# A change to a kernel

A Trainium2 kernel in raw Bass. Each change is traced through the code before it is run; then its result is given, and at the end why.

## The inputs

From the reference program:

~~~python
D_MODEL = 2048
BATCH = 1
SEQ = 256
DEPTH = 1
MEM_LEN = 256
RWKV_HEADS = 16
RWKV_HEAD_DIM = 64
RWKV_WIDTH = RWKV_HEADS * RWKV_HEAD_DIM
ATT_Q_HEADS = 16
ATT_KV_HEADS = 4
ATT_HEAD_DIM = 64
ATT_WIDTH = ATT_Q_HEADS * ATT_HEAD_DIM
ATT_KV_WIDTH = ATT_KV_HEADS * ATT_HEAD_DIM
MIX_WIDTH = RWKV_WIDTH + ATT_WIDTH
WINDOW = 128
BLOCK = 128
DECAY_RANK = 96
ICLR_RANK = 96
VRES_RANK = 64
GATE_RANK = 256
GN_EPS = 64e-5
RWKV_COLS = 3 * RWKV_WIDTH + 2 * DECAY_RANK + 2 * ICLR_RANK + GATE_RANK
IN_COLS = RWKV_COLS + ATT_WIDTH + 2 * ATT_KV_WIDTH
N_BUCKETS = 32
MAX_DISTANCE = 128
XATT_HEADS = 4
XATT_HEAD_DIM = 128
XATT_WIDTH = XATT_HEADS * XATT_HEAD_DIM
N_GROUPS = 4
EXPERTS_PER_GROUP = 8
TOP_K = 2
D_EXPERT = 512
EPS = 1e-6
NEG_INF = -1e30
kernel_name = "hymba_rwkv7_swa_hmoe_encoder"
~~~

The reference program's inputs, by name, type and shape:

~~~text
x: float32 [1, 256, 2048]
mem: float32 [1, 256, 2048]
w_in: float32 [1, 2048, 5248]
shift_prev: float32 [1, 3712]
shift_next: float32 [1, 3712]
decay_w0: float32 [1, 2, 1024]
decay_w2: float32 [1, 2, 96, 1024]
iclr_a0: float32 [1, 2, 1024]
iclr_a2: float32 [1, 2, 96, 1024]
gate_w2: float32 [1, 256, 1024]
vres_v0: float32 [0, 1024]
vres_w1: float32 [0, 1024, 64]
vres_w2: float32 [0, 64, 1024]
k_k: float32 [1, 1024]
k_a: float32 [1, 1024]
r_k: float32 [1, 1024]
ln_x_gain: float32 [1, 1024]
ln_x_bias: float32 [1, 1024]
att_sink: float32 [1, 16]
att_out_gain: float32 [1, 1024]
rel_bias_table: float32 [32, 16]
w_out: float32 [1, 2048, 2048]
norm_mix: float32 [1, 2048]
norm_xatt: float32 [1, 2048]
mem_norm: float32 [1, 2048]
xatt_wq: float32 [1, 2048, 512]
xatt_wk: float32 [1, 2048, 512]
xatt_wv: float32 [1, 2048, 512]
xatt_wo: float32 [1, 512, 2048]
norm_moe: float32 [1, 2048]
router_coarse_w: float32 [1, 2048, 4]
router_coarse_b: float32 [1, 4]
router_fine_w: float32 [1, 2048, 32]
router_fine_b: float32 [1, 4, 8]
expert_w_gate: float32 [1, 4, 8, 2048, 512]
expert_w_up: float32 [1, 4, 8, 2048, 512]
expert_w_down: float32 [1, 4, 8, 512, 2048]
final_norm: float32 [2048]
~~~

## The kernel

This version passes the check below. Parts that the changes do not touch are left out, as marked.

~~~python
import math
from contextlib import ExitStack
import numpy as np
import concourse.bass as bass
from concourse import mybir
F32 = mybir.dt.float32
I32 = mybir.dt.int32
ALU = mybir.AluOpType
ACT = mybir.ActivationFunctionType
AX = mybir.AxisListType
ds = bass.ds
P = 128
D, T, TB = 2048, 256, 2
KD = D // P
C = 1024
CT = C // P
# ... lines 17 to 20 left out
BAND = 3 * P
# ... lines 22 to 30 left out
NCST = 1225
# ... lines 32 to 36 left out
def constants():
    c = np.zeros((P, NCST), np.float32)
# ... lines 39 to 50 left out
    for b in range(TB):
# ... lines 52 to 61 left out
    return {"cst": c, "bucket": onehot, "band": np.ascontiguousarray(band)}
class Chain:
    def __init__(self, eng, sem):
        self.eng, self.sem, self.base, self.n = eng, sem, 0, 0
    def add(self, ins):
        ins.then_inc(self.sem, 1)
        self.n += 1
    def sync(self):
        self.eng.wait_ge(self.sem, self.base + self.n)
    def link(self, ins):
        self.add(ins)
        self.sync()
    def enter(self, i, per):
        self.before = self.base + self.n
# ... lines 76 to 83 left out
def encoder(nc, a, out):
    with ExitStack() as ctx:
# ... lines 86 to 92 left out
        tokA = sb("tokA", [P, TB, D])
# ... lines 94 to 99 left out
        cst = sb("cst_sb", [P, NCST])
# ... lines 101 to 106 left out
        ident = cst[:, ID:ID + P]
        tokB = sw[:].rearrange("p z c t -> p z (c t)")
        ringf = ring[:].rearrange("p s n -> p (s n)")
        tokAf = tokA[:].rearrange("p b d -> p (b d)")
# ... lines 111 to 113 left out
        def slot_d(s):
            return ring[:, s, :].rearrange("p (k n) -> p k n", n=D)
        lw = rkvf[:, 0:3 * C].rearrange("p (j c) -> p j c", j=3)
# ... lines 117 to 126 left out
        bias = late[:, 0:4 * BAND].rearrange("p (i e j) -> p i e j", i=2, e=2)
# ... lines 128 to 173 left out
        M_S1, M_S2 = (rest[:, 24 * T + C * n:24 * T + C * n + C].rearrange("p (k t) -> p k t", t=P) for n in range(2))
# ... lines 175 to 180 left out
        wr = cst[:, BO:BO + KD * NR].rearrange("p (k n) -> p k n", k=KD)
        rb = cst[:, BO + 576:BO + 576 + NR]
        gain_moe = cst[:, BO + 612:BO + 612 + KD]
# ... lines 184 to 196 left out
        sqp = st[:, 40:48]
# ... lines 198 to 201 left out
        def fin_part(b, h, n):
            o = D // 2 * n + F * h
            return tokA[:, b, o:o + F]
        idle = gg[:, 0:2, :].rearrange("p c t -> p (c t)")
        wrel = nc.dram_tensor("wrel", (AH, 512), F32)
        h_dram = nc.dram_tensor("h_dram", (T, D), F32)
# ... lines 208 to 213 left out
        RC = 3 * C
        RA = RC + 640
        stream = [(w_in[:, :, RC:RC + 384], 384), (w_in[:, :, RC + 384:RC + 640], 256), (w_in[:, :, RA + C:RA + C + F], F)]
# ... lines 217 to 220 left out
        stream += [(a["xatt_wo"].rearrange("(k p) n -> p k n", p=P), D)]
# ... lines 222 to 230 left out
        names = """x_in0 x_in1 first_std first_hn part0 part1 part2 cst_in par_in par_in_pool lora_in rel_in wrel_out bias_in0 bias_in1 x2_in mem_in gain_in route_in
        gathered h_out landed_b up_rest dn_lo dn_hi out_done zeroed prm_tr prm_ok dve_chain dve_chain2 act_chain
        sq_done ln_done std_done rw_nrm rw_vare rw_std hn_done hn_tr hn_ev_a hn_ev_v tile_mm tile_ev tile_sh lora_act
# ... lines 234 to 238 left out
        m_gate m_sil m_up m_hg m_tr m_xe m_htr m_hT m_dn m_ya m_yv r_oht r_ohtok r_vals r_pick fin_a row_sum comb added w_part gate_rest fin_o pool_step""".split()
        S = {n: sem(n) for n in names}
# ... lines 241 to 257 left out
        def turn_of(quad, m):
            return m if isinstance(quad, int) and quad == 0 and m < 4 else m - 1
        def ahead_of(k):
            k0, home = [x for x in AHEAD if x[0] <= k][-1]
            return home[:, F * (k - k0):F * (k - k0) + F]
        def in_k(p):
            return PLACE[p % 4].rearrange("p (k n) -> p k n", n=F)
        def in_d(p):
# ... lines 266 to 271 stand in the diff
            def by(v, n):
                return v.rearrange("(r n) -> r n", n=n)
            todo = [(0, r, by(a[name], P)) for r, name in ((P_MIX, "norm_mix"), (P_XATT, "norm_xatt"), (P_MEM, "mem_norm"), (P_MOE, "norm_moe"))]
            for r, name in ((P_SP, "shift_prev"), (P_SN, "shift_next")):
                todo += [(0, r, by(a[name][0:RC], P)), (2, (r - P_SP) // (P_SN - P_SP), by(a[name][RC:RC + 4 * DR], 4 * DR)),
                         (0, r + 27, by(a[name][RC + 4 * DR:RC + 640], P))]
            todo += [(1, r - P, a[name].rearrange("z (r n) -> (z r) n", n=P)) for r, name in ((P_W0, "decay_w0"), (P_A0, "iclr_a0"))]
            todo += [(1, r - P, by(a[name], P)) for r, name in ((P_KK, "k_k"), (P_KA, "k_a"), (P_RK, "r_k"), (P_LG, "ln_x_gain"),
                                                               (P_LB, "ln_x_bias"), (P_AG, "att_out_gain"))]
            eng.wait_ge(S["zeroed"], 1)
            for i, r, src in todo[part::3]:
                dst = plow[r:r + 1] if i == 2 else praw[r:r + src.shape[0], i, 0:src.shape[1]]
                eng.dma_start(dst, src).then_inc(S[done], 16)
        @block.sync
# ... lines 286 to 292 stand in the diff
                src, w = stream[n]
                dst = slot_d(s) if w == D else slot_k(s, w)
# ... lines 295 to 300 stand in the diff
                    sp.wait_ge(S["prm_tr"], 1)
                if n == 12:
                    sp.wait_ge(S["rw_yp"], CT)
                if n in (3, 4):
                    for j in range(4):
                        d = dst[:, :, P * j:P * j + P].rearrange("p k (e n) -> p k e n", e=2)
                        v = src.rearrange("p k (e j n) -> p k e j n", e=2, j=4)[:, :, :, j, :]
                        for e in range(2):
                            sp.dma_start(d[:, :, e], v[:, :, e]).then_inc(landed[s], 16)
                elif n == 0:
                    for q in range(4):
                        k = slice(4 * q, 4 * q + 4)
# ... lines 313 to 327 left out
            def gate_up_halves(p, name, e):
                for h, done in ((0, HALF_SEM[p % 4]), (1, PLACE_SEM[p % 4])):
                    c = slice(SLOT // 2 * h, SLOT // 2 * h + SLOT // 2)
                    sp.dma_start(PLACE[p % 4][:, c], columns(name, e)[:, c]).then_inc(done, 16)
            def down_columns(p, e):
                v = a["wd"][e].rearrange("(h p c) n -> p h c n", h=2, p=P)
                for n, done in ((0, HALF_SEM[p % 4]), (1, PLACE_SEM[p % 4])):
                    c = slice(D // 2 * n, D // 2 * n + D // 2)
                    for h in range(2):
                        sp.dma_start(in_d(p)[:, 2 * h:2 * h + 2, c], v[:, h, :, c]).then_inc(done, 16)
            def quad(q, j0, begins=False, ends=False):
# ... lines 339 to 351 left out
                if ends:
                    sp.wait_ge(S["m_gate"], j0 + 5)
                    sp.dma_start(gain_fin, bass.AP(tensor=a["final_norm"].tensor, offset=0, ap=[[0, P], [1, D]])).then_inc(S["gain_in"], 16)
# ... lines 355 to 363 left out
            for q in range(4):
# ... lines 365 to 367 left out
                if q == 3:
                    sp.wait_ge(S["xs_tr"], XH)
                    put_ahead(2)
                    for b in range(TB):
                        sp.wait_ge(S["r_rows"], 7 + b)
                        sp.dma_start(hv[:, b], tokB[:, b]).then_inc(S["h_out"], 16)
# ... lines 374 to 389 left out
            for k in range(4):
# ... lines 391 to 394 left out
                c = slice(4 * F * k, 4 * F * k + 4 * F)
                sp.dma_start(PLACE[1][:, c], columns("wg", 2)[:, c]).then_inc(S["gate_rest"] if k < 3 else PLACE_SEM[1], 16)
            for n in range(2):
                c = slice(D // 2 * n, D // 2 * n + D // 2)
                src = a["wu"][2].rearrange("(p k r) n -> p k (r n)", p=P, r=D // F)
# ... lines 400 to 403 left out
            for n in range(2):
                c = slice(D // 2 * n, D // 2 * n + D // 2)
                src = a["wg"][3].rearrange("(p k r) n -> p k (r n)", p=P, r=D // F)
# ... lines 407 to 422 left out
            for b in range(TB):
                for n, done in ((0, "fin_a"), (1, "fin_o")):
                    q = slice(D // 2 * n, D // 2 * n + D // 2)
                    sp.wait_ge(S[done], 2 * b + 2)
                    sp.dma_start(ov[:, b, q], tokA[:, b, q]).then_inc(S["out_done"], 16)
            sp.wait_ge(S["out_done"], 16 * 4)
        @block.gpsimd
        def _(pool):
# ... lines 431 to 438 left out
            pool.wait_ge(S["hn_done"], 1)
# ... lines 440 to 447 left out
            for jq in range(8):
# ... lines 449 to 451 left out
                pool.dma_start(bias[:, jq % 2], toep).then_inc(S[f"bias_in{jq % 2}"], 16)
# ... lines 453 to 455 left out
            eye = cst[:, IC:IC + CH].unsqueeze(1).broadcast_to([P, 2, CH])
            for n in range(4 * CT):
                pool.wait_ge(S["rw_mask"], n + 1)
                pool.tensor_tensor(PRN[1][:, n % 4, :, 1, :], GB[:, n % 4, :, 0, :], eye, ALU.add).then_inc(S["rw_plus"], 1)
                if n % 4 == 3:
                    for b in range(TB):
# ... lines 462 to 476 left out
            pool.dma_start(tokA[:], a["x"].rearrange("(b p) d -> p b d", p=P)).then_inc(S["x2_in"], 16)
            pool.dma_start(memtok, a["mem"].rearrange("(b p) d -> p b d", p=P)).then_inc(S["mem_in"], 16)
# ... lines 479 to 482 left out
            pool.dma_start(rb[:, 0:NG], bass.AP(tensor=a["bc"].tensor, offset=0, ap=[[0, P], [1, NG]])).then_inc(S["route_in"], 16)
            pool.dma_start(rb[:, NG:NR], bass.AP(tensor=a["bf"].tensor, offset=0, ap=[[0, P], [1, NE]])).then_inc(S["route_in"], 16)
            for n in range(8):
                q, b = n // 2, n % 2
                pool.wait_ge(S["xw_add"], n + 1)
                pool.tensor_copy(tokB[:, b, :].rearrange("p (k q) -> p k q", k=KD)[:, :, 32 * q:32 * q + 32],
                                 tokA[:, b, F * q:F * q + F].rearrange("p (q k) -> p k q", k=KD)).then_inc(S["r_rows"], 1)
            pool.wait_ge(S["r_mm"], 1)
            pool.memset(xg, 0.0).then_inc(S["zeroed"], 1)
            pool.wait_ge(S["zeroed"], 5)
            pool.wait_ge(S["h_out"], 16 * TB)
            def gather():
                pool.indirect_dma_start(xg, None, h_dram.ap(), bass.IndirectOffsetOnAxis(sidx[:, 0:1], 0),
                                        bounds_check=T - 1, oob_is_err=False).then_inc(S["gathered"], 16)
            pool.wait_ge(S["r_cnt"], 1)
            pool.wait_ge(S["m_tr"], 1)
            gather()
            pool.wait_ge(S["r_cntv"], 1)
            blocks = pool.value_load(nblk[0:1, 0:1], min_val=1, max_val=T // CAP)
            with pool.Fori(0, blocks) as b:
                def following(duo, first=False):
# ... lines 504 to 519 left out
        def stat(n, k):
            return st[:, n * 6 + 2 * k:n * 6 + 2 * k + 2]
        NORMS = [(tokA, tokB, tokB, hnT, P_MIX), (memtok, memjunk, memtok, memT, P_MEM),
                 (tokA, tokB, tokB, hnT, P_XATT)]
        S_BANK = (4, 0)
        KEYS_AT = (16, 17, 22, 23)
        WO_BANK, TR_BANK = (0, 1, 2, 3, 4, 5, 0, 1), (0, 1, 2, 3, 4, 5, 2, 3)
        @block.scalar
# ... lines 528 to 534 stand in the diff
            log_and_exp()
            eps = dprm[:, 38:39]
            def squares(n, ready, value):
                src, junk = NORMS[n][0], NORMS[n][1]
                act.wait_ge(ready, value)
                for b in range(TB):
                    if n == 1 and b == 1:
                        act.wait_ge(S["sq_done"], 3)
                    A(junk[:, 0 if n == 1 else b, :], src[:, b, :], ACT.Square, accum_out=stat(n, 0)[:, b:b + 1]).then_inc(S["sq_done"], 1)
            def std(n, turn_, ready, value, width=D):
                act.wait_ge(S[ready], value)
                A(stat(n, 2), stat(n, 0), ACT.Ln, scale=1.0 / width, bias=eps).then_inc(S["ln_done"], 1)
                act.wait_ge(S["ln_done"], 2 + turn_)
                A(stat(n, 2), stat(n, 2), ACT.Exp, scale=-0.5).then_inc(S["std_done"], 1)
            def turned(n):
                dst, g = NORMS[n][3], NORMS[n][4]
                for k in range(2, KD, 4):
                    act.wait_ge(S["hn_tr"], KD // 2 * n + k // 2 + 1)
                    for c in (k, k + 1):
                        src = ps[:, k // 2, T * (c % 2):T * (c % 2) + T]
# ... lines 555 to 566 stand in the diff
                act.wait_ge(S["tile_mm"], m + 1)
                if n >= 2:
                    act.wait_ge(S["tile_sh"], n - 1)
                A(raw[0:rows_, n % 2, 1:T + 1], ps[0:rows_, m % 2, 0:T], ACT.Copy).then_inc(S["tile_ev"], 1)
            def lora_out(c):
                act.wait_ge(S["lora_mm"], c + 1)
                for z in range(2):
                    A(sw[:, z, c, :], ps[:, 2 + z, 0:T], ACT.Sigmoid, bias=prm[:, P_W0 + 8 * z + c:P_W0 + 8 * z + c + 1])
                    A(aa[:, z, c, :], ps[:, 4 + z, 0:T], ACT.Sigmoid, bias=prm[:, P_A0 + 8 * z + c:P_A0 + 8 * z + c + 1])
                A(gg[:, c, :], ps[:, 6, 0:T], ACT.Copy).then_inc(S["lora_ev"], 1)
# ... lines 577 to 583 left out
            for m in range(6, 18):
                act.wait_ge(S["tile_mm"], m)
                src = ps[:, (m - 1) % 2, 0:T]
                if m < 8:
                    A(kx[0:64, m - 6, 0, :], src[0:64], ACT.Copy)
                    A(kx[64:128, m - 6, 1, :], src[64:128], ACT.Copy).then_inc(S["tile_ev"], 1)
                elif m < 10:
                    A(vtok[:, m - 8, :], src, ACT.Copy).then_inc(S["tile_ev"], 1)
                else:
                    A(qT[:, m - 10, :], src, ACT.Copy).then_inc(S["tile_ev"], 1)
# ... lines 594 to 597 left out
            def pt_out(i):
# ... lines 599 to 601 left out
                A(probT[:, i % 2].rearrange("p e b q -> p (e b q)"), ps[:, 6 + i % 2, :], ACT.Copy).then_inc(S["pt_ev"], 1)
            def exp_scores(i):
                jq, qb = i // 2, i % 2
                act.wait_ge(S["sc_max"], i + 1)
                for e in range(2):
                    h = 8 * (jq // 4) + jq % 4 + 4 * e
                    ins = A(prob[:, i % 2, e, :], prob[:, i % 2, e, :], ACT.Exp, bias=negm[:, qb, h:h + 1],
                            accum_out=den[:, qb, h:h + 1])
                ins.then_inc(S["pr_done"], 1)
            gam = exps[:, 0:8]
            def exponential(p, n, now=False):
# ... lines 613 to 618 left out
                if n in (3, 7):
                    q = slice(0, 3) if n == 3 else slice(5, 8)
                    A(gam[:, q], exps[:, 16:19] if n == 3 else exps[:, 28:31], ACT.Exp, scale=-C0).then_inc(S["rw_exp"], 1)
                elif n < 8:
                    to, of, sign = ((E_R0, Q0, -1), (E_B0, Q0, 1), (E_A0, QA, -1), None, (E_R1, Q1, -1), (E_B1, Q1, 1), (E_A1, CS1, 1))[n]
                    A(ew[:, to], ew[:, of], ACT.Exp, scale=sign * C0)
            def key_norm(p):
                act.wait_ge(S["rw_n2e"], p + 1)
                A(ew[:, SQ], ew[:, SQ], ACT.Ln).then_inc(S["rw_nrm"], 1)
                act.wait_ge(S["rw_nrm"], 2 * p + 1)
                A(ew[:, SQ], ew[:, SQ], ACT.Exp, scale=-0.5).then_inc(S["rw_nrm"], 1)
            def head_std(p):
                act.wait_ge(S["rw_vare"], p + 1)
                A(VAR, VAR, ACT.Ln).then_inc(S["rw_std"], 1)
                act.wait_ge(S["rw_std"], 2 * p + 1)
                A(VAR, VAR, ACT.Exp, scale=-0.5).then_inc(S["rw_std"], 1)
            for j in range(24):
# ... lines 636 to 640 left out
                if j == 17:
                    act.wait_ge(S["sc_sum"], 17)
                    A(skt, skt, ACT.Exp).then_inc(S["ya_sq"], 1)
                if j == 18:
                    act.wait_ge(S["ya_done"], 18)
                    for b in range(TB):
                        A(yajunk[:, b, :], ya[:, b, :], ACT.Square, accum_out=stat(4, 0)[:, b:b + 1]).then_inc(S["ya_sq"], 1)
                if j == 20:
                    for n in range(8):
                        exponential(0, n, now=True)
                    std(4, 1, "ya_sq", 3, C)
                if j == 21:
                    key_norm(0)
            for c in range(CT):
                act.wait_ge(S["ya_tr"], c // 2 * 2 + 2)
                A(yaT[:, c, :], ps[:, 2 + c // 2, T * (c % 2):T * (c % 2) + T], ACT.Copy,
                  scale=prm[:, P_AG + c:P_AG + c + 1]).then_inc(S["ya_ev"], 1)
            def pair_(p, first, last, next_):
# ... lines 659 to 662 left out
                for g in range(4):
                    act.wait_ge(S["rw_x0"], 4 * p + g + 1)
                    A(XB[:, g], ps[:, 2 * g:2 * g + 2, 0:P], ACT.Copy)
                    A(NB[:, g, 0:P], ps[:, 2 * g, P:T], ACT.Copy).then_inc(S["rw_x0ev"], 1)
                for n in range(24):
# ... lines 668 to 673 left out
                    k = (slice(0, 3, 2), slice(0, 3), slice(0, 3), slice(0, 3), slice(1, 3), slice(1, 2))[l]
                    got = ps[:, 2 * g:2 * g + 2, 0:3 * CH].rearrange("p e (k n) -> p e k n", k=3)
                    ins = A(PRN[(l + 1) % 2][:, g, :, k], got[:, :, k], ACT.Copy)
                    if n in KEYS_AT:
                        ins = A(NB[:, g, P:F - P], ps[:, 2 * g, T:F], ACT.Copy)
# ... lines 679 to 681 left out
                for g in range(4):
                    act.wait_ge(S["rw_xf"], 4 * p + g + 1)
                    A(X[:, g].rearrange("p m e n -> p e m n"), ps[:, 2 * g:2 * g + 2, 0:P].rearrange("p e (m n) -> p e m n", m=2),
                      ACT.Copy).then_inc(S["rw_xe"], 1)
                for i in range(3):
                    for z in range(2):
                        act.wait_ge(S["rw_s"], 6 * p + 2 * i + z + 1)
                        A(SS[:, z, i % 2, :], ps[:, S_BANK[i % 2] + 2 * z, T:T + CH], ACT.Copy).then_inc(S["rw_se"], 1)
                if next_:
                    for n in range(8):
                        exponential(p + 2, n)
            pair_(0, True, False, True)
            with act.Fori(0, CT - 3) as i:
                pair_(i + 1, False, False, True)
# ... lines 696 to 702 stand in the diff
                for c in (2 * r, 2 * r + 1):
                    src = ps[:, 0, T * (c % 2):T * (c % 2) + T]
                    ins = A(memT[:, c, :], src, ACT.Copy, scale=prm[:, P_MEM + c:P_MEM + c + 1])
                ins.then_inc(S["hn_ev_a"], 1)
            squares(2, S["op_add"], W_ADDS)
            std(2, 3, "sq_done", 6)
            for n in range(2):
                act.wait_ge(S["xk_mm"], n + 1)
                A(kxT[:, 2 * n:2 * n + 2, :].rearrange("p f t -> p (f t)"), ps[:, 0, :], ACT.Copy).then_inc(S["xk_ev"], 1)
            turned(2)
            def queries(f):
                act.wait_ge(S["xk_mm"], 3 + f)
                A(qxT[:, f, :], ps[:, f % 2, 0:T], ACT.Copy).then_inc(S["xk_ev"], 1)
            def exp_head(h):
                act.wait_ge(S["xs_max"], h + 1)
                for b in range(TB):
                    k = 2 * h + b
                    A(xp[:, h, b, :], ps[:, 2 + h % 2, T * b:T * b + T], ACT.Exp, bias=exps[:, 8 + k:9 + k], scale=XD ** -0.5,
                      accum_out=exps[:, 16 + k:17 + k]).then_inc(S["xs_exp"], 1)
            def head_turned(h):
                act.wait_ge(S["xs_tr"], h + 1)
                A(xpT[:, h].rearrange("p b t -> p (b t)"), ps[:, 4 + h % 2, :], ACT.Copy).then_inc(S["xs_trev"], 1)
            def head_out(h):
                act.wait_ge(S["xo_mm"], h + 1)
                A(oT[:, h, :], ps[:, 6 + h % 2, 0:T], ACT.Copy).then_inc(S["xo_ev"], 1)
# ... lines 728 to 739 left out
            def row_squares(n):
                q, b = n // 2, n % 2
                act.wait_ge(S["xw_add"], n + 1)
                act.wait_ge(S["sq_done"], 6 + n)
                A(row_junk, tokA[:, b, F * q:F * q + F], ACT.Square, accum_out=sqp[:, 4 * b + q:4 * b + q + 1]).then_inc(S["sq_done"], 1)
            def rows_turned(n, c0=0):
# ... lines 746 to 748 left out
                A(hnT[:, k:k + 4 - c0, P * b:P * b + P], src, ACT.Copy).then_inc(S["r_ev"], 1)
            row_squares(0)
            row_squares(1)
            for n in range(2, 7):
                row_squares(n)
                rows_turned(n - 2)
            rows_turned(5)
            rows_turned(6)
            row_squares(7)
            rows_turned(7, 2)
            std(3, 4, "row_sum", 1)
            for n in ("m_sil", "m_ya", "r_ohtok"):
                act.sem_inc(S[n], 1)
            act.wait_ge(S["r_m"], 1)
            ac.link(A(rt[:, 100:108].rearrange("p (b n) -> p b n", b=2), rt[:, 100:108].rearrange("p (b n) -> p b n", b=2), ACT.Exp))
            A(rt[:, 108:110], rt[:, 108:110], ACT.Exp).then_inc(S["r_oh"], 1)
            act.wait_ge(S["r_cntv"], 1)
            blocks = act.value_load(nblk[0:1, 0:1], min_val=1, max_val=T // CAP)
            with act.Fori(0, blocks) as b:
                def square(k, n, t, h):
                    o = 4 * t + 2 * n + h
                    return A(rows_junk[:, k % 4, :], fin_part(t, h, n), ACT.Square, accum_out=sqp[:, o:o + 1])
                def table(d):
                    duo = b * (NE // 2) + d
                    act.wait_ge(S["r_tab"], duo + 1)
                    for e in range(2):
                        for h in range(2):
                            ins = A(tab[CAP * h:CAP * h + CAP, ds(2 * d + e, 1)].rearrange("p o v -> p (o v)"),
                                    ps[CAP * e:CAP * e + CAP, 6, 3 * e:3 * e + 3], ACT.Copy)
                    ins.then_inc(S["r_tabok"], 1)
                def turned_rows(j, duo):
                    act.wait_ge(S["r_oht"], duo + 1)
                    act.wait_ge(S["comb"], 4 * j + 4)
                    for e in range(2):
                        for h in range(2):
                            ins = A(OHT[CAP * h:CAP * h + CAP, e], ps[CAP * e:CAP * e + CAP, 7, 0:T], ACT.Copy)
                    ins.then_inc(S["r_ohtok"], 1)
                def job(d, i, first=False, last=False):
# ... lines 787 to 797 left out
                    A(sil, ps[:, 0, 0:T], ACT.Silu, scale=tab[:, ds(e, 1), 2]).then_inc(S["m_sil"], 1)
                    act.wait_ge(S["comb"], 4 * j + 2)
                    act.wait_ge(S["m_dn"], 2 * j + 2)
                    A(ysb[:, 0:F], ps[:, 4, :], ACT.Copy).then_inc(S["m_ya"], 1)
                    if last:
# ... lines 803 to 808 left out
                        A(ysb[:, F:2 * F], ps[:, 5, :], ACT.Copy).then_inc(S["m_yv"], 1)
                    if i == 0:
                        turned_rows(j, b * (NE // 2) + d)
                job(0, 0, first=True)
                job(0, 1)
                with act.Fori(1, NE // 2 - 1) as d:
                    job(d, 0)
                    job(d, 1)
                job(NE // 2 - 1, 0)
                job(NE // 2 - 1, 1, last=True)
            def last_std(t):
                one = slice(t, t + 1)
                act.wait_ge(S["row_sum"], t + 2)
                A(stat(5, 2)[:, one], stat(5, 0)[:, one], ACT.Ln, scale=1.0 / D, bias=eps).then_inc(S["ln_done"], 1)
                act.wait_ge(S["ln_done"], 7 + t)
                A(stat(5, 2)[:, one], stat(5, 2)[:, one], ACT.Exp, scale=-0.5).then_inc(S["std_done"], 1)
            for i, (n, t, h) in enumerate(FIN):
                if i < 4:
                    continue
                act.wait_ge(S["added"], blocks * (8 * NE) + (i + 1))
                square(i, n, t, h).then_inc(S["sq_done"], 1)
                if i == 6:
                    last_std(0)
            def scaled(t, h):
                A(fin_part(t, h, 0), gained[:, t, F * h:F * h + F], ACT.Copy, scale=stat(5, 2)[:, t:t + 1]).then_inc(S["fin_a"], 1)
# ... lines 834 to 841 left out
        def _(dve):
# ... lines 843 to 845 left out
            def normed(n):
                src, _, dst, _, _ = NORMS[n]
                dve.wait_ge(S["std_done"], n + 1)
                for b in range(TB):
                    ins = V.tensor_scalar(dst[:, b, :], src[:, b, :], stat(n, 2)[:, b:b + 1], None, ALU.mult)
                    if b == 0:
                        dc.add(ins)
                    else:
                        ins.then_inc(S["hn_done"], 1)
            vals = rt[:, 516:708].rearrange("p (b e v) -> p b e v", b=2, e=NE)
            def turned(n):
                dst, g = NORMS[n][3], NORMS[n][4]
                for k in range(0, KD, 4):
                    dve.wait_ge(S["hn_tr"], KD // 2 * n + k // 2 + 1)
                    for c in (k, k + 1):
                        src = ps[:, k // 2, T * (c % 2):T * (c % 2) + T]
                        ins = V.tensor_scalar(dst[:, c, :], src, prm[:, g + c:g + c + 1], None, ALU.mult)
                    ins.then_inc(S["hn_ev_v"], 1)
# ... lines 864 to 870 stand in the diff
            low = ps[:, 7, 208:214].rearrange("p (j i) -> p i j", i=2)
            dc.add(V.tensor_copy(prm[:, P_SP + 24:P_SP + 27], low[:, 0, :]))
            V.tensor_copy(prm[:, P_SN + 24:P_SN + 27], low[:, 1, :]).then_inc(S["prm_ok"], 1)
            dve.wait_ge(S["prm_ok"], 2)
            dc.sync()
            turned(0)
            dc.link(V.tensor_tensor(dprm[:, 0:30], prm[:, P_SP:P_SP + 30], prm[:, P_SN:P_SN + 30], ALU.add))
            dc.link(V.tensor_scalar(dprm[:, 0:30], dprm[:, 0:30], -1.0, 1.0, ALU.mult, ALU.add))
            dc.link(V.tensor_scalar(dprm[:, 30:38], prm[:, P_KA:P_KA + 8], -1.0, 1.0, ALU.mult, ALU.add))
            def shift(m, n, dst, col, rows_, scratch):
                dve.wait_ge(S["tile_ev"], m + 1)
                r, o = raw[0:rows_, n % 2], scratch[0:rows_, n % 2]
                dc.link(V.tensor_scalar(o, r[:, 1:T + 1], dprm[0:rows_, col:col + 1], None, ALU.mult))
                dc.link(V.scalar_tensor_tensor(o, r[:, 0:T], prm[0:rows_, P_SP + col:P_SP + col + 1], o, ALU.mult, ALU.add))
                V.scalar_tensor_tensor(dst, r[:, 2:T + 2], prm[0:rows_, P_SN + col:P_SN + col + 1], o, ALU.mult, ALU.add).then_inc(S["tile_sh"], 1)
            dve.wait_ge(S["hn_done"], 1)
# ... lines 887 to 896 left out
            def biased(i):
                jq, qb = i // 2, i % 2
                h = 8 * (jq // 4) + jq % 4
                hs = slice(h, h + 5, 4)
# ... lines 901 to 907 left out
                keys = slice(last, last - T if last >= T else None, -1)
                V.scalar_tensor_tensor(pr, ps[:, 4 + i % 2, :].rearrange("p (e j) -> p e j", e=2), 0.125,
                                       bias[:, jq % 2, :, keys], ALU.mult, ALU.add).then_inc(S["sc_sum"], 1)
                dve.wait_ge(S["sc_sum"], i + 1)
                dc.link(V.tensor_reduce(negm[:, qb, hs], pr, AX.X, ALU.max))
                dc.link(V.tensor_tensor(negm[:, qb, hs], negm[:, qb, hs], sinkb[:, hs], ALU.max))
# ... lines 914 to 928 left out
            dc.link(V.tensor_tensor(den, den, skt, ALU.add))
            dc.link(V.reciprocal(den, den))
            dve.wait_ge(S["ya_done"], 16)
            for b in range(TB):
# ... lines 933 to 940 left out
            def halves(f):
                for e in range(2):
                    f(e, slice(CH * e, CH * e + CH))
            def keys(p):
                dc.link(V.tensor_scalar(ew[:, KKR], tile_of(rkv, p + 8), of(P_KK, p), None, ALU.mult))
                V.tensor_tensor(ew[:, SQ], ew[:, KKR], ew[:, KKR], ALU.mult).then_inc(S["rw_sq"], 1)
            def sums(p, z):
                dc.add(V.tensor_tensor_scan(ew[:, CS0 + z], cst[:, SM:SM + T], tile_of(sw[:, z], p), 0.0, ALU.mult, ALU.add))
# ... lines 949 to 971 left out
            def bonus_terms(p):
                dc.sync()
                dc.link(V.tensor_tensor(ew[:, BON], ew[:, KD0], ew[:, KD1], ALU.add))
# ... lines 975 to 990 left out
            def products_bk(p, z, signal=True):
                eb = E_B0 if z == 0 else E_B1
                dc.add(V.tensor_tensor(BT[:, z, :], ew[:, KKR], ew[:, eb], ALU.mult))
                dc.link(V.tensor_tensor(KT[:, z, :], ew[:, KD0 + z], ew[:, eb], ALU.mult))
# ... lines 995 to 997 left out
                else:
                    dc.link(ins)
# ... lines 1000 to 1005 left out
            def deviation(p, src):
                dve.wait_ge(S["rw_yp"], p + 1)
                dc.link(V.scalar_tensor_tensor(DEV, src, -1.0 / 64, Yp, ALU.mult, ALU.add))
# ... lines 1009 to 1013 left out
            def normed_head(p):
                dc.sync()
                dc.link(V.tensor_tensor(DEV, DEV, VAR, ALU.mult))
                dc.add(V.tensor_scalar(DEV, DEV, of(P_LG, p), of(P_LB, p), ALU.mult, ALU.add))
            def gated(p):
                dc.sync()
                dc.link(V.tensor_tensor(DEV, DEV, BNS, ALU.add))
# ... lines 1021 to 1028 left out
            def mask(p, g):
                z = g // 2
                mk = cst[:, MK + P * z:MK + P * z + P].unsqueeze(1).unsqueeze(1).broadcast_to([P, 2, 2, P])
# ... lines 1032 to 1034 left out
            def w_t1(n, k=slice(0, CT)):
# ... lines 1036 to 1047 left out
            def pair_(p, first, last, next_):
# ... lines 1049 to 1081 left out
                for g in range(4):
# ... lines 1083 to 1089 left out
                    V.scalar_tensor_tensor(TT[:, g, :], cst[:, IC:IC + CH], gam_now[:, 4 * z + 1 + b:4 * z + 2 + b],
# ... lines 1091 to 1104 left out
                dc.link(V.tensor_tensor(Yp[:, CH:T], Yp[:, CH:T], ps[:, 5, T + CH:2 * T], ALU.add))
# ... lines 1106 to 1115 left out
            for b in range(TB):
                V.tensor_scalar(ya[:, b, :], ya[:, b, :], stat(4, 2)[:, b:b + 1], None, ALU.mult).then_inc(S["ya_hn"], 1)
# ... lines 1118 to 1168 left out
                w_ops[0] += 1
                ins = V.tensor_copy(dst, x) if y is None else V.tensor_tensor(dst, x, y, ALU.add)
                ins.then_inc(S["op_add"], 1)
            def product(i):
                return ps[:, i, 0:T]
            def w_add(n, b, j, x):
                o = F * n + T * j
                w_op(tokA[:, b, o:o + T], tokA[:, b, o:o + T], x)
# ... lines 1177 to 1183 stand in the diff
                    made(n, 1)
                    w_add(n, 0, 0, product(2))
                    dve.wait_ge(*later("w_p1", 1))
                    w_t1(n, slice(0, CT - 1))
                    made(n, 2)
                    w_op(W_U, product(1), None)
                    w_add(n, 0, 0, W_U)
                    w_t1(n, slice(CT - 1, CT))
# ... lines 1192 to 1223 left out
            def memory_block(n, rows_):
                lo, hi = slice(0, T), slice(T, 2 * T)
# ... lines 1226 to 1248 left out
            for h in range(XH):
                dve.wait_ge(S["xs_mm"], h + 1)
                m_ = exps[:, 8 + 2 * h:10 + 2 * h]
                dc.link(V.tensor_reduce(m_, ps[:, 2 + h % 2, :].rearrange("p (b m) -> p b m", b=2), AX.X, ALU.max))
# ... lines 1253 to 1255 left out
                dc.link(V.reciprocal(dn, dn))
                for b in range(TB):
# ... lines 1258 to 1263 left out
            def row_rstd():
                dve.wait_ge(S["sq_done"], 14)
                V.tensor_reduce(stat(3, 0), sqp.rearrange("p (b q) -> p b q", b=2), AX.X, ALU.add).then_inc(S["row_sum"], 1)
                dve.wait_ge(S["std_done"], 4)
            def logits(b):
                dve.wait_ge(S["r_mm"], b + 1)
                dc.add(V.scalar_tensor_tensor(lg[:, b], ps[:, 6 + b, 0:NR], stat(3, 2)[:, b:b + 1], rb, ALU.mult, ALU.add))
# ... lines 1271 to 1273 left out
            for n in range(8):
                b, q = n % 2, slice(F * (n // 2), F * (n // 2) + F)
                dve.wait_ge(S["xw_mm"], n + 1)
                V.tensor_tensor(tokA[:, b, q], tokA[:, b, q], ps[:, WO_BANK[n], :], ALU.add).then_inc(S["xw_add"], 1)
# ... lines 1278 to 1286 left out
            before_ = cst[:, LT:LT + 64].rearrange("p (x y) -> p x y", x=8)
            def ranks(x, n, pairs, out_):
# ... lines 1289 to 1293 left out
                for b in range(TB):
                    dc.add(V.tensor_tensor(pairs[:, b, :, n:2 * n], pairs[:, b, :, n:2 * n], before_[:, 0:n, 0:n], ALU.mult))
                dc.sync()
                dc.link(V.tensor_reduce(out_, pairs, AX.X, ALU.add))
# ... lines 1298 to 1302 left out
            dc.link(V.tensor_scalar(goh, rank[:, :, 0:NG], 0.0, None, ALU.is_equal))
            t4 = t32.rearrange("p b (g x) -> p b g x", g=NG)
            for b in range(TB):
                dc.add(V.tensor_tensor(t4[:, b], fl[:, b], goh[:, b].unsqueeze(2).broadcast_to([P, NG, EPG]), ALU.mult))
            dc.sync()
            dc.link(V.tensor_reduce(fs, t32.rearrange("p b (g x) -> p b x g", g=NG), AX.X, ALU.add))
# ... lines 1309 to 1311 left out
            dc.link(V.tensor_scalar(both, rank, 2.0, None, ALU.is_lt))
            MM = rs(452, NE)
            for b in range(TB):
# ... lines 1315 to 1331 left out
            dc.link(V.tensor_reduce(f2, two, AX.X, ALU.add))
# ... lines 1333 to 1338 left out
            dc.link(V.tensor_tensor(pos, ps[:, 1, 0:2 * NE].rearrange("p (b n) -> p b n", b=2), free, ALU.add))
            def one_hot(t, d):
                pb = pos[:, t, ds(2 * d, 2)].unsqueeze(2).broadcast_to([P, 2, CAP])
                iota = cst[:, IO:IO + CAP].unsqueeze(1).broadcast_to([P, 2, CAP])
# ... lines 1343 to 1346 left out
            dc.link(V.tensor_reduce(cnt[:, 4:5], ps[:, 3, 0:NE], AX.X, ALU.max))
            dc.link(V.tensor_tensor(cnt[:, 0:4], cnt[:, 4:5].broadcast_to([P, 4]), cst[:, TH:TH + 4], ALU.is_gt))
            dc.link(V.tensor_reduce(cnt[:, 5:6], cnt[:, 0:4], AX.X, ALU.add))
# ... lines 1350 to 1360 left out
            dc.link(V.tensor_tensor(w1, w1, pg, ALU.mult))
            dc.link(V.reciprocal(w1, w1))
            dc.link(V.tensor_tensor(w1, w1, stat(3, 2).unsqueeze(2), ALU.mult))
            dc.link(V.tensor_tensor(w2, w1, ex, ALU.mult))
            M1, M2 = rs(260, NE), rs(324, NE)
            for b in range(TB):
# ... lines 1367 to 1371 left out
            for b in range(TB):
                dc.add(V.tensor_copy(vals[:, b, :, 0], cst[:, TV + b:TV + b + 1].broadcast_to([P, NE])))
                dc.add(V.tensor_scalar(t32[:, b], M2[:, b], w2[:, b], None, ALU.mult))
                dc.add(V.tensor_copy(vals[:, b, :, 2], stat(3, 2)[:, b:b + 1].broadcast_to([P, NE])))
            dc.sync()
            for b in range(TB):
# ... lines 1378 to 1390 left out
            with dve.Fori(0, blocks) as b:
# ... lines 1392 to 1397 left out
                def job(d, i, first=False, last=False):
# ... lines 1399 to 1416 left out
                        one_hot(0, d + 1)
                        one_hot(1, d + 1).then_inc(S["r_ohv"], 1)
                    if not first and not last:
                        add_rows(j - 1, 2, COMB_BANK)
                        add_rows(j - 1, 3, COMB_BANK)
                    if last:
                        dc.link(V.tensor_scalar(pos, pos, -float(CAP), None, ALU.add))
                        one_hot(0, 0)
                        one_hot(1, 0).then_inc(S["r_ohv"], 1)
                        add_rows(j, 0, LAST_BANK)
                        add_rows(j, 1, LAST_BANK)
                        dve.wait_ge(S["gain_in"], 16 * b + 16)
                        dve.wait_ge(S["added"], 8 * j + 12)
                        for t in range(TB):
                            for h in range(2):
                                V.tensor_tensor(gained[:, t, F * h:F * h + F], fin_part(t, h, 0), gain_fin[:, F * h:F * h + F], ALU.mult)
                    if last:
                        picked(duo + 1)
                        add_rows(j, 2, LAST_BANK)
                        add_rows(j, 3, LAST_BANK)
                    else:
                        dve.wait_ge(S["comb"], 4 * j + 4)
                        dve.wait_ge(S["m_dn"], 2 * j + 3)
# ... lines 1440 to 1452 left out
            def last_sum(t, squares):
                dve.wait_ge(S["sq_done"], squares)
                V.tensor_reduce(stat(5, 0)[:, t:t + 1], sqp[:, 4 * t:4 * t + 4], AX.X, ALU.add).then_inc(S["row_sum"], 1)
            def scaled(t, h):
                V.scalar_tensor_tensor(fin_part(t, h, 1), fin_part(t, h, 1), stat(5, 2)[:, t:t + 1],
                                       gain_fin[:, D // 2 + F * h:D // 2 + F * h + F], ALU.mult, ALU.mult).then_inc(S["fin_o"], 1)
# ... lines 1459 to 1462 left out
            scaled(0, 1)
            dve.wait_ge(S["std_done"], 6)
            for h in range(2):
                scaled(1, h)
        @block.tensor
        def _(pe):
            mm = nc.tensor.matmul
            tr = nc.tensor.transpose
# ... lines 1471 to 1477 stand in the diff
                src = NORMS[n][2]
                for k in range(KD):
                    for b in range(TB):
                        o = T * (k % 2) + P * b
                        ins = tr(ps[:, k // 2, o:o + P], src[:, b, P * k:P * k + P], ident)
                    if k % 2:
                        ins.then_inc(S["hn_tr"], 1)
            def landing(n):
                pe.wait_ge(landed[where[n]], arrived[n])
            def first_turn(b, k):
                o = T * (k % 2) + P * b
                return tr(ps[:, k // 2, o:o + P], tokB[:, b, P * k:P * k + P], ident)
            pe.wait_ge(S["cst_in"], 16)
            pe.wait_ge(S["first_hn"], 1)
            for k in range(KD - 2):
                first_turn(0, k)
            pe.wait_ge(S["par_in"], 16 * 12)
            pe.wait_ge(S["par_in_pool"], 16 * 6)
            for i in range(2):
                tr(ps[:, 7, P * i:P * i + P], praw[:, i, :], ident)
            for j in range(3):
                ins = tr(ps[:, 7, 208 + 2 * j:210 + 2 * j], plow[:, j:j + 4 * DR - 2:3], ident[0:2, 0:2])
# ... lines 1500 to 1505 stand in the diff
            pe.wait_ge(S["prm_ok"], 2)
            for k in (KD - 2, KD - 1):
                for b in range(TB):
                    ins = first_turn(b, k)
            ins.then_inc(S["hn_tr"], 1)
            def tile(m, w):
                rows_ = w(0)
                if m >= 2:
# ... lines 1514 to 1522 left out
                    ins = mm(ps[0:rows_, m % 2, 0:T], lhs, hnT[:, k, :], start=k == 0, stop=k == KD - 1)
                ins.then_inc(S["tile_mm"], 1)
            def cols(s, w, o, n, step=1):
                view = slot_k(s, w)
                return lambda *x: n if x[0] == 0 else view[:, x[1], o:o + (n - 1) * step + 1:step]
            def leave(s, m):
                pe.wait_ge(S["tile_mm"], m)
# ... lines 1530 to 1536 stand in the diff
                    pe.wait_ge(S["lora_ev"], c)
                q = slice(P * c, P * c + P)
                for j in range(3):
                    for g in range(4):
                        r = slice(32 * g, 32 * g + 32)
                        mm(ps[:, 2 + g, 0:T], lw[r, j, q], lact[r, j, :], start=j == 0, stop=j == 2)
                for k in range(2):
# ... lines 1544 to 1555 left out
            for b in range(TB):
# ... lines 1557 to 1579 left out
            def turn_p(i):
# ... lines 1581 to 1583 left out
                for e in range(2):
                    for b in range(TB):
# ... lines 1586 to 1588 left out
            def values(i):
# ... lines 1590 to 1593 left out
                for e in range(2):
                    for b in range(TB):
# ... lines 1596 to 1598 left out
            ones2 = cst[:, BO:BO + P]
# ... lines 1600 to 1622 left out
            for c in range(CT):
                for b in range(TB):
# ... lines 1625 to 1639 left out
            def half_of(c):
                return slice(CH * c, CH * c + CH)
            def pair_(p, first, last):
                pe.wait_ge(S["rw_prep"], p + 1)
                for g in range(4):
# ... lines 1645 to 1655 left out
                    for i, keys_ in enumerate((BT, KT)):
                        for c in range(2):
                            t = slice(P * b + CH * c, P * b + CH * c + CH)
# ... lines 1659 to 1755 left out
                for b in range(TB):
# ... lines 1757 to 1842 left out
            def memory_turn(r):
                if r == 0:
                    pe.wait_ge(S["hn_done"], 2)
                else:
                    pe.wait_ge(S["hn_ev_a"], 4 + r)
                for c in (2 * r, 2 * r + 1):
                    for b in range(TB):
# ... lines 1850 to 1878 left out
            def keys_turned(n):
                for f in (2 * n, 2 * n + 1):
                    for b in range(TB):
# ... lines 1882 to 1901 left out
            pe.wait_ge(S["hn_done"], 3)
# ... lines 1903 to 1905 left out
            def scored(h):
# ... lines 1907 to 1909 left out
                for b in range(TB):
                    ins = mm(ps[:, 2 + h % 2, T * b:T * b + T], qxT[:, h, P * b:P * b + P], kxT[:, h, :], start=True, stop=True)
                ins.then_inc(S["xs_mm"], 1)
            def head_turn(h):
# ... lines 1914 to 1916 left out
                for m in range(TB):
                    for b in range(TB):
# ... lines 1919 to 1921 left out
            def valued(h):
# ... lines 1923 to 1925 left out
                for m in range(TB):
# ... lines 1927 to 1945 left out
            def attended(n, heads=range(XH)):
                b, q = n % 2, slice(F * (n // 2), F * (n // 2) + F)
# ... lines 1948 to 1953 left out
            def row_turn(n):
# ... lines 1955 to 1960 left out
                for i in range(4):
                    o = F * (n // 2) + P * i
                    bank = TR_BANK[n] + (n == 7 and i >= 2)
                    ins = tr(ps[:, bank, P * i:P * i + P], tokA[:, b, o:o + P], ident)
# ... lines 1965 to 2008 left out
            su, on = cst[:, SU:SU + P], cst[:, ON:ON + P]
            def stay_warm(n):
                for _ in range(WARM_ROUTE[n]):
                    mm(ps[:, 5, 0:T], ident, cst[:, ID:ID + T], start=True, stop=True)
# ... lines 2013 to 2046 left out
            def combine(i, q, banks):
                n, t = q // 2, q % 2
                for h in range(2):
                    rows_ = slice(CAP * h, CAP * h + CAP)
                    ins = mm(ps[:, banks[q][h], :], OHT[rows_, i, P * t:P * t + P], ysb[rows_, F * n:F * n + F], start=True, stop=True)
                ins.then_inc(S["comb"], 1)
            def pick(duo):
                pe.wait_ge(S["r_ohv"], duo + 1)
                pe.wait_ge(S["r_ohtok"], duo + 1)
                for t in range(TB):
                    ins = mm(ps[:, 7, 0:1], OH[:, t].rearrange("p e c -> p (e c)"), cst[:, TV + t:TV + t + 1], start=t == 0, stop=t == 1)
                ins.then_inc(S["r_pick"], 1)
            def table(d):
                for t in range(TB):
# ... lines 2061 to 2070 left out
            with pe.Fori(0, blocks) as b:
                def job(quad, r, first=False, last=False):
# ... lines 2073 to 2138 left out
                    if i == 0:
                        pe.wait_ge(S["r_cnt"], duo + 1)
                        for t in range(TB):
# ... lines 2142 to 2162 left out
                    for n in range(2):
# ... lines 2164 to 2169 left out
                        for k in range(4):
# ... lines 2171 to 2175 left out
                            for h in range(2):
                                o = D // 2 * n + F * h
# ... lines 2178 to 2201 left out
def kernel(**inputs):
# ... lines 2203 to 2212 left out
    for n, w in (("wg", (NE, D, F)), ("wu", (NE, D, F)), ("wd", (NE, F, D)), ("bf", (NE,))):
# ... lines 2214 to 2218 left out
    out = nc.dram_tensor("out", (T, D), F32, kind="ExternalOutput").ap()
    encoder(nc, aps, out)
    r = run(nc, [{f"in_{n}": v for n, v in arrays.items()}], core_ids=[0])
    return r.results[0]["out"].reshape(1, T, D)
~~~

## The check

Each version is built for the chip and then run in the instruction-level simulator with its race detector on. The run must end, and the outputs must be finite and agree with the reference within bounds. A version can fail by a data race, a semaphore race, a deadlock, NaN or inf, wrong values, a read of memory that it has not written, or a refusal by the build. The simulator fills memory that was never written with NaN and refuses most reads of bytes that still belong to an earlier tile.

## Change 1, to the kernel above

~~~diff
--- before.py
+++ after.py
@@ -266,6 +266,7 @@
             return PLACE[p % 4].rearrange("p (k n) -> p k n", n=D)
         HALF_SEM = (S["x_in0"], S["x_in1"], S["part1"], S["part2"])
         HALF_BASE = 16
+        FRONT = (S["x2_in"], S["mem_in"])
         LAST_DOWN = (5, 2, 11, 8)
         block = ctx.enter_context(nc.Block())
         def rows(eng, part, done="par_in"):
@@ -286,7 +287,9 @@
         def _(sp):
             xv = a["x"].rearrange("(b p) d -> p b d", p=P)
             for b in range(TB):
-                sp.dma_start(tokA[:, b], xv[:, b]).then_inc(S[f"x_in{b}"], 16)
+                for h in range(2):
+                    c = slice(C * h, C * h + C)
+                    sp.dma_start(tokA[:, b, c], xv[:, b, c]).then_inc(S[f"x_in{b}"] if h else FRONT[b], 16)
             rows(sp, 1)
             for n in range(19):
                 s = where[n]
@@ -295,6 +298,7 @@
                 if uses[n] > 1:
                     sp.wait_ge(used[s], uses[n] - 1)
                 if n == 2:
+                    sp.dma_start(cst[:, P:NCST], a["cst"][:, P:NCST]).then_inc(S["lora_in"], 16)
                     for q, name in ((0, "decay_w2"), (64, "iclr_a2")):
                         sp.dma_start(lw[q:q + 64], a[name].rearrange("z (i j) c -> (z i) j c", j=3)).then_inc(S["lora_in"], 16)
                     sp.dma_start(gw2, a["gate_w2"].rearrange("(k p) c -> p k c", p=P)).then_inc(S["lora_in"], 16)
@@ -528,7 +532,7 @@
         def _(act):
             ac = Chain(act, S["act_chain"])
             A = nc.scalar.activation
-            act.dma_start(cst[:], a["cst"]).then_inc(S["cst_in"], 16)
+            act.dma_start(cst[:, 0:P], a["cst"][:, 0:P]).then_inc(S["cst_in"], 16)
             rows(act, 0)
             def log_and_exp():
                 nc.scalar.add_instruction(mybir.InstLoadActFuncSet(name=nc.get_next_instruction_name(), act_func_set_id=LOG_EXP_SET))
@@ -555,12 +559,19 @@
                         ins = A(dst[:, c, :], src, ACT.Copy, scale=prm[:, g + c:g + c + 1])
                     ins.then_inc(S["hn_ev_a"], 1)
             for b in range(TB):
+                one = slice(b, b + 1)
+                act.wait_ge(FRONT[b], 16)
+                ac.link(A(tokB[:, b, 0:C], tokA[:, b, 0:C], ACT.Square, accum_out=stat(0, 0)[:, one]))
+                ac.add(A(stat(0, 1)[:, one], stat(0, 0)[:, one], ACT.Identity, scale=1.0 / D, bias=eps))
                 act.wait_ge(S[f"x_in{b}"], 16)
-                A(tokB[:, b, :], tokA[:, b, :], ACT.Square, accum_out=stat(0, 0)[:, b:b + 1]).then_inc(S["sq_done"], 1)
+                A(tokB[:, b, C:D], tokA[:, b, C:D], ACT.Square, accum_out=sqp[:, one]).then_inc(S["sq_done"], 1)
+                ac.sync()
                 act.wait_ge(S["sq_done"], b + 1)
-                A(stat(0, 2)[:, b:b + 1], stat(0, 0)[:, b:b + 1], ACT.Ln, scale=1.0 / D, bias=eps).then_inc(S["ln_done"], 1)
+                A(stat(0, 2)[:, one], sqp[:, one], ACT.Ln, scale=1.0 / D, bias=stat(0, 1)[:, one]).then_inc(S["ln_done"], 1)
                 act.wait_ge(S["ln_done"], b + 1)
-                A(stat(0, 2)[:, b:b + 1], stat(0, 2)[:, b:b + 1], ACT.Exp, scale=-0.5).then_inc(S["first_std"], 1)
+                A(stat(0, 2)[:, one], stat(0, 2)[:, one], ACT.Exp, scale=-0.5).then_inc(S["first_std"], 1)
+            act.wait_ge(S["first_std"], 2)
+            A(tokB[:, 1, C:D], tokA[:, 1, C:D], ACT.Copy, scale=stat(0, 2)[:, 1:2]).then_inc(S["first_hn"], 1)
             act.wait_ge(S["prm_ok"], 1)
             turned(0)
             def tile_raw(m, n, rows_):
@@ -696,7 +707,7 @@
             pair_(CT - 2, False, False, False)
             pair_(CT - 1, False, True, False)
             head_std(CT - 1)
-            squares(1, S["mem_in"], 16)
+            squares(1, S["mem_in"], 32)
             std(1, 2, "sq_done", 4)
             for r in range(KD // 2):
                 act.wait_ge(S["hn_tr"], KD // 2 + r + 1)
@@ -864,7 +875,8 @@
             for b in range(TB):
                 one = slice(b, b + 1)
                 dve.wait_ge(S["first_std"], b + 1)
-                V.tensor_scalar(tokB[:, b, :], tokA[:, b, :], stat(0, 2)[:, one], None, ALU.mult).then_inc(S[("first_hn", "hn_done")[b]], 1)
+                c = slice(0, C if b else D)
+                V.tensor_scalar(tokB[:, b, c], tokA[:, b, c], stat(0, 2)[:, one], None, ALU.mult).then_inc(S[("first_hn", "hn_done")[b]], 1)
             dve.wait_ge(S["prm_tr"], 1)
             V.tensor_copy(prm[:, 0:208], ps[:, 7, 0:208]).then_inc(S["prm_ok"], 1)
             dve.wait_ge(S["prm_ok"], 1)
@@ -1177,7 +1189,7 @@
             def made(n, count):
                 dve.wait_ge(S["op_mm"], 7 * n + count)
             w_ops = [0]
-            dve.wait_ge(S["x2_in"], 16)
+            dve.wait_ge(S["x2_in"], 32)
             for n in range(4):
                 dve.wait_ge(landed[where[L_OUT + n]], arrived[L_OUT + n])
                 if n == 0:
@@ -1471,7 +1483,7 @@
             pe.wait_ge(S["zeroed"], 2)
             for _ in range(TINY):
                 mm(ps[0:32, 6, 0:1], idle[:, 0:32], idle[:, 0:1], start=True, stop=True)
-            pe.wait_ge(S["x_in0"], 16)
+            pe.wait_ge(FRONT[0], 16)
             for _ in range(WARM_START):
                 mm(ps[:, 6, 0:T], idle[:, 0:P], idle[:, T:2 * T], start=True, stop=True)
             def turn(n):
@@ -1500,6 +1512,8 @@
             ins.then_inc(S["prm_tr"], 1)
             pe.wait_ge(S["hn_done"], 1)
             for k in range(KD - 2):
+                if k == CT:
+                    pe.wait_ge(S["first_hn"], 2)
                 ins = first_turn(1, k)
                 if k % 2:
                     ins.then_inc(S["hn_tr"], 1)
@@ -1530,7 +1544,7 @@
                 pe.sem_inc(used[s], 1)
             def lora_up(c):
                 if c == 0:
-                    pe.wait_ge(S["lora_in"], 48)
+                    pe.wait_ge(S["lora_in"], 64)
                     pe.wait_ge(S["lora_act"], 2)
                     pe.wait_ge(S["rel_ok"], 1)
                 if c >= 1:
~~~

### Trace

1. The hunks, in order.
   - A name `FRONT = (x2_in, mem_in)`.
   - SP splits each x row block into column halves: front half to `FRONT[b]`, back half to `x_in{b}`.
   - SP loads `cst[:, P:NCST]` at `n == 2` and increments `lora_in`.
   - ACT loads only `cst[:, 0:P]` for `cst_in`.
   - ACT sums squares per half through `stat(0, 0)`, `stat(0, 1)`, `sqp`, `act_chain`; it then scales `tokB[:, 1, C:D]` and increments `first_hn`.
   - ACT's `mem_in` threshold goes from 16 to 32.
   - DVE scales all of row block 0, but only columns 0:C of block 1.
   - DVE's `x2_in` threshold goes from 16 to 32.
   - PE's warm start waits `FRONT[0]`.
   - PE waits `first_hn >= 2` at k = 8 of row block 1.
   - PE waits `lora_in >= 64`.

2. The x loads. For b = 0 the two DMAs write `tokA[:, 0, 0:1024]` and `tokA[:, 0, 1024:2048]`, each with its own semaphore. Each semaphore gets exactly 16 from its DMA, so `>= 16` means that half has landed; the Trainium skill's DMA page says only the full 16 shows that. `x_in0` and `x_in1` still reach 16, which agrees with `HALF_BASE = 16`. This closes.

3. Can the later Pool DMAs on `x2_in` and `mem_in` meet the early waits for 16? Pool issues them after `pool.wait_ge(S["hn_done"], 1)`. That increment comes from DVE after `first_std >= 2`, and ACT gives that only after both of its `FRONT` waits. PE's `FRONT[0]` wait precedes its turns, and Pool's loop on `rw_mask` lies far behind PE's lora work. The late waits need 16 + 16 = 32, and both were raised to 32. Other waiters could only be in omitted lines. It closes on the printed ones.

4. The constants. `ident` is `cst[:, ID:ID + P]`; the value of `ID` is left out, so whether columns 0:P are the identity cannot be settled here. `lora_in` now counts 1 + 2 + 1 DMAs, 64, matching PE's wait. DVE's pair work uses `sw`, produced by ACT after `lora_mm`, which PE signals after that wait; `eye` follows `rw_mask`. The ordering of those printed reads is carried through PE.

5. ACT, b = 0. `ac.link` on the first Square waits for `act_chain` 1, so Identity reads a finished `stat(0, 0)`. Identity computes S0/D + eps into `st[:, 2:3]`, chain 2. The second Square waits `x_in0` and puts its sum in `st[:, 40:41]`, `sq_done` 1. `ac.sync` waits for chain 2 and the next wait for `sq_done` 1. Then Ln computes ln(S1/D + S0/D + eps), the same quantity as before. For b = 1 the chain values are 3 and 4, the columns `st[:, 3:4]` and `st[:, 41:42]`.

6. Are the new operands legal? Identity takes an SBUF per-partition bias, and the skill's ScalarE page lists identity among the filler functions of every set, so the log-exp set holds it. `sqp[:, one]` is one fp32 column, as in `row_squares`. The later `row_squares` writes come after waits on `sq_done`, far behind the Ln reads. `sq_done` and `ln_done` keep their totals, 2 each. Closed.

7. The tokB halves. ACT's Square wrote junk in `tokB[:, 1, C:D]`; ACT waited `sq_done >= 2` before its Copy there, so that overwrite is ordered. DVE writes `tokB[:, 1, 0:C]` after `first_std >= 2`, behind the chain wait on the other junk. The two engines write disjoint columns. In the PE loop, k = 0..7 reads columns 0..1023 after `hn_done >= 1`, and k = 8 starts at column 1024 after `first_hn >= 2`. Both `first_hn` increments are needed for 2, so that second wait is sound.

8. Now the first wait on the same semaphore. PE has:
   `pe.wait_ge(S["first_hn"], 1)`
   and then `first_turn(0, k)` for k = 0..13, reading `tokB[:, 0, ...]`. Before the change only DVE's b = 0 instruction incremented `first_hn`. Now there are two sources:
   - DVE: `tensor_scalar(tokB[:, 0, 0:2048], ...)`, index `("first_hn", "hn_done")[0]`, after `first_std >= 1`.
   - ACT: the Copy of `tokB[:, 1, C:D]`, after `first_std >= 2`.
   Is ACT's increment ordered after DVE's, or after PE's wait?

9. Between `first_std` 1 and ACT's Copy, ACT waits on `FRONT[1]`, its own chain, `x_in1`, `sq_done`, `ln_done`, `first_std`. All are incremented by DMAs or by ACT itself. None is set by DVE or PE. So ACT can reach its Copy while DVE's b = 0 operation is still unstarted. The value 1 of `first_hn` may then mean "ACT finished the back half of row block 1", with `tokB[:, 0, :]` still holding Square junk. The `prm_ok` wait that ties ACT to DVE stands after the Copy and orders nothing here.

10. Does timing or some other PE wait close it? `cst_in` comes from a DMA; `par_in` stands after the row block 0 turns. Neither follows DVE. In usual timing DVE's 2048-column pass should finish before ACT has done two half squares, Identity, Ln, Exp and a Copy for b = 1, so values may well be right. That is a likelihood and not an ordering: the engines are unsynchronized except by semaphores, as the skill's architecture page states. The wait for 1 can be met by different increments.

11. The remaining consequence. If ACT's increment meets the wait, PE's read of `tokB[:, 0]` is unordered with DVE's write, so a data race sits behind the same semaphore fault. Separately, `hn_done >= 1` no longer covers ACT's read of `tokA[:, 1, C:D]`; Pool's lines right after its wait are left out, so whether it overwrites those bytes cannot be told.

12. Weighing. Counts, arithmetic, operands and the split constants hold on the printed lines, with `ID` unseen. The fault that the printed lines show is `first_hn`, incremented by DVE and by ACT without an order between them, while PE waits for the first value only. It does not depend on a particular schedule to exist, and a detector that examines waits meets it near the start, at the row block 0 turns. The forecast is a semaphore race, with a data race on `tokB[:, 0]` as the second possibility.

Verdict before the run: it fails with a semaphore race (chance of passing: 9 in 100).

### Result

The version failed with a semaphore race.

~~~text
SemaphoreRace: Activation (I-991) increments semaphore 109:first_hn from 1 to 2 and is not ordered after PE (I-4133)'s wait for it >= 1, which can be met by DVE (I-2241) (incremented it to 1) and also by this update: on hardware the wait may pass after either.
~~~

## Trying a fix

Steps 8 and 9 name this fault: Activation I-991 is the new Copy, DVE I-2241 the row-block-0 scaling, PE I-4133 the wait for 1 on semaphore 109. ACT must first wait for DVE's increment. Step 11's Pool gap likely matters too, so Pool waits for both.

~~~diff
--- before.py
+++ after.py
@@ -442,4 +442,5 @@
             rows(pool, 2, "par_in_pool")
             pool.wait_ge(S["hn_done"], 1)
+            pool.wait_ge(S["first_hn"], 2)
             pool.memset(tokAf[:, 2048:3072], 0.0).then_inc(S["zeroed"], 1)
             pool.wait_ge(used[2], 1)
@@ -572,4 +573,5 @@
                 A(stat(0, 2)[:, one], stat(0, 2)[:, one], ACT.Exp, scale=-0.5).then_inc(S["first_std"], 1)
             act.wait_ge(S["first_std"], 2)
+            act.wait_ge(S["first_hn"], 1)
             A(tokB[:, 1, C:D], tokA[:, 1, C:D], ACT.Copy, scale=stat(0, 2)[:, 1:2]).then_inc(S["first_hn"], 1)
             act.wait_ge(S["prm_ok"], 1)
~~~

ACT's increment now follows the DVE increment that PE's wait for 1 counts, so only DVE can supply the first value. DVE's row block 0 needs only ACT's earlier first_std, so no cycle arises; counts stay the same. Pool's wait for 2 orders any reuse of tokA behind ACT's Copy. A remaining risk is an unseen early reader of the split constants, or ID not being 0. Chance of passing: 82 in 100.

The patched version stopped with an error in the simulator.

~~~text
RuntimeError: Attempt to update semaphore #121 x2_in in software dma but it must start at 0 and instead its value is 16
~~~

### A second try, on top of the first

The run shows the reported race no longer stopping the check; another fault, which the first one hid, now shows. The change put SP's front halves on x2_in and mem_in. The front half of row block 0 leaves x2_in, number 121, at 16, and Pool's later load of tokA updates it by software DMA, which requires 0 at its first use. mem_in holds 16 in the same way, so it would stop next. Raising the waits to 32 could not cure that. Pool's two loads need semaphores that no hardware DMA has raised. par_in_pool is Pool's own: its six row loads bring it to 96, as PE's wait shows. Two loads more give 128, and waiting for the full 128 on DVE and ACT leaves no doubt which load landed. New names could exceed the semaphores left.

~~~diff
--- before.py
+++ after.py
@@ -480,6 +480,6 @@
                         pool.tensor_tensor(W_S4[:, k], W_A12[:, k], W_S2[:, k], ALU.subtract).then_inc(S["w_s"], 1)
             pool.wait_ge(S["rw_tte"], 4 * CT)
-            pool.dma_start(tokA[:], a["x"].rearrange("(b p) d -> p b d", p=P)).then_inc(S["x2_in"], 16)
-            pool.dma_start(memtok, a["mem"].rearrange("(b p) d -> p b d", p=P)).then_inc(S["mem_in"], 16)
+            pool.dma_start(tokA[:], a["x"].rearrange("(b p) d -> p b d", p=P)).then_inc(S["par_in_pool"], 16)
+            pool.dma_start(memtok, a["mem"].rearrange("(b p) d -> p b d", p=P)).then_inc(S["par_in_pool"], 16)
             pool.wait_ge(S["hn_tr"], 16)
             pool.dma_start(wr[:, :, 0:NG], a["wc"].rearrange("(k p) n -> p k n", p=P)).then_inc(S["route_in"], 16)
@@ -710,5 +710,5 @@
             pair_(CT - 1, False, True, False)
             head_std(CT - 1)
-            squares(1, S["mem_in"], 32)
+            squares(1, S["par_in_pool"], 16 * 8)
             std(1, 2, "sq_done", 4)
             for r in range(KD // 2):
@@ -1192,5 +1192,5 @@
                 dve.wait_ge(S["op_mm"], 7 * n + count)
             w_ops = [0]
-            dve.wait_ge(S["x2_in"], 32)
+            dve.wait_ge(S["par_in_pool"], 16 * 8)
             for n in range(4):
                 dve.wait_ge(landed[where[L_OUT + n]], arrived[L_OUT + n])
~~~

SP alone now raises x2_in and mem_in, each to 16, and Pool alone raises par_in_pool, from 0. PE's wait for 96 precedes Pool's last two loads through the later rw_mask chain, so it stays unambiguous. Both waits for 128 count every increment, and the loads are issued together, so no cycle arises. An unseen waiter on par_in_pool, or a further fault that this stop hid, remains possible. Chance of passing: 84 in 100.

The patched version passed the check.

The run confirms, in the simulator and not on a chip, that the patched version passes. It cures both faults. ACT's Copy now waits for DVE's row block 0 scaling, and DVE and ACT each wait for both Pool loads, though the DVE wait needs only the load of `tokA` and the ACT wait only that of `memtok`. Pool's wait for `first_hn` 2 was a guess at left-out lines; no run tested it alone. The first try's diff prints the next line, a `memset` of `tokAf[:, 2048:3072]`, which is `tokA[:, 1, 0:C]`; ACT's Copy reads columns C:D, so that line does not need the wait. The wait also orders only what Pool does after it and what waits on that, not any reuse of `tokA`. That only Pool raises `par_in_pool`, and that `rw_mask` puts Pool's last two loads behind PE's wait for 96, also rests on left-out lines.

## Why change 1 failed

The deciding rule comes from the first message: a wait that different, unordered updates can meet is refused. An increment that the wait did not count is safe when it is ordered after the wait, or after the increments that the wait counted. Before the change only DVE incremented `first_hn` in the printed lines, which protected `first_turn(0, k)`.

The second fault has its own rule: the Trainium skill's DMA page says that a DMA's semaphore must be 0 at its first DMA use, and the second message applies this to a software DMA on a semaphore that a hardware DMA had already raised. Before the change the printed lines let only Pool's loads raise `x2_in` and `mem_in`.

A run of the failing version on the chip could give wrong values: the skill's architecture page says engines synchronize only through semaphores, so PE could transpose Square junk. How often that would happen is not run.

The trace in hindsight. Steps 8 and 9 decided the first fault. Step 3 closed too early: it compared the counts on `x2_in` and `mem_in` and missed that Pool's software DMA needs its semaphore at 0. Step 12's "Counts" carries that gap on. `mem_in` was never reported; that it would fail next is inferred from the same lines.

The data race on `tokB[:, 0]` in step 11 follows from the wait on `first_hn`; it was not reported.

The patched version keeps the split constants, so its pass settles step 4's doubt about `ID` for the simulator. Step 11's doubt about `hn_done` stays open only for the left-out lines after that `memset`, because the patch added a Pool wait there. Step 4's `lora_mm` signal rests on left-out lines. So does step 10's claim that `par_in` does not follow DVE, because `zeroed` has its first increment there. Step 10's timing was an estimate.

To carry over. When a second engine's increment is added to a semaphore, check every existing wait for a lower count, not only the new wait for the sum: unless the new increment is ordered after that lower wait, or after the increments that it counts, it can meet it in place of the intended one. When a semaphore is reused for a DMA, check also which kind of DMA raises it next and whether that one must find it at 0.
